# A change to a kernel

A Trainium2 kernel in raw Bass. Each change is traced through the code before it is run; then its result is given, and at the end why.

## The inputs

From the reference program:

~~~python
D_MODEL = 1024
BATCH = 1
SEQ = 512
DEPTH = 1
D_CONV = D_MODEL
CONV_K = 3
HEAD_DIM = 64
N_HEADS = D_MODEL // HEAD_DIM
N_KV_HEADS = 4
GROUP = N_HEADS // N_KV_HEADS
D_ATTN = N_HEADS * HEAD_DIM
D_KV = N_KV_HEADS * HEAD_DIM
WINDOW = 128
BLOCK = 128
ROPE_THETA = 10000.0
D_FF = 2816
N_MOD = 9
EPS = 1e-6
ADA_INIT = 0.5
NEG_INF = -1e30
IN_SPLITS = [D_CONV, D_CONV, D_CONV, D_ATTN, D_KV, D_KV, D_MODEL, D_MODEL]
IN_OFFSETS = [int(o) for o in np.cumsum(IN_SPLITS)[:-1]]
D_IN = int(sum(IN_SPLITS))
MEM_LEN = 256
MIX_WIDTH = D_MODEL
HGRN_WIDTH = MIX_WIDTH // 2
MLSTM_WIDTH = MIX_WIDTH - HGRN_WIDTH
HGRN_HEADS = 4
HGRN_HEAD_DIM = HGRN_WIDTH // HGRN_HEADS
MLSTM_HEADS = 4
MLSTM_HEAD_DIM = MLSTM_WIDTH // MLSTM_HEADS
CONV_WIDTH = 5
XATTN_HEADS = 4
XATTN_HEAD_DIM = D_MODEL // XATTN_HEADS
D_FF_2 = 4 * D_MODEL
CHUNK = 64
NORM_EPS = 1e-6
MLSTM_FGATE_BIAS = 3.0
D_IN_2 = 5 * HGRN_WIDTH + 4 * MLSTM_WIDTH + 4 * MLSTM_HEADS
_drawn_inputs = setup_inputs
def setup_inputs(seed=0):
    out = dict(first_inputs(seed))
    for name, value in second_inputs(seed + 1).items():
        if name != "x":
            out[name + "_2"] = value
    return out
def setup_inputs(seed=0):
    import zlib
    import numpy as np
    out = dict(_drawn_inputs(seed))
    spreads = {}
    factors = {'g_ffn1': 5.853,
     'sinks': 8.0,
     'g_ffn2': 6.203,
     'norm_xattn_2': 8.0,
     'norm_mem_2': 7.83,
     'hgrn_norm_2': 2.776,
     'mlstm_conv_b_2': 8.0,
     'mlstm_norm_2': 3.161,
     'norm_mlp_2': 6.451}
    for name, (base, spread) in spreads.items():
        noise = np.random.default_rng([zlib.crc32(name.encode()), seed]).standard_normal(out[name].shape)
        drawn = base * np.exp(spread * noise) if base else spread * noise
        out[name] = __import__('jax').numpy.asarray(drawn.astype(out[name].dtype))
    for name, factor in factors.items():
        out[name] = (out[name] * factor).astype(out[name].dtype)
    return out
~~~

## The kernel

This version passes the check below. Parts that the changes do not touch are left out, as marked.

~~~python
import math
from contextlib import ExitStack
import numpy as np
import concourse.bass as bass
from concourse import mybir
ALU = mybir.AluOpType
ACT = mybir.ActivationFunctionType
AX_X = mybir.AxisListType.X
F32 = mybir.dt.float32
F32R = mybir.dt.float32r
U8 = mybir.dt.uint8
P = 128
S = 512
D = 1024
DC = D // P
NB = S // P
EPS = 1e-6
N_MOD = 9
N_ADA = N_MOD * DC
FF = 2816
FF_PARTS = (8, 8, 6)
# ... lines 22 to 24 left out
MEM = 256
NH2 = 4
LEVELS = 7
# ... lines 28 to 32 left out
XATTN_SCALE = (D // NH2) ** -0.5
MLSTM_LOG_SCALE = -0.5 * math.log(P)
BIG = 1e30
V_FFN_LEN = 2 * (FF // P) + len(FF_PARTS) * DC
V_XK = 0
V_XV = V_XK + DC
V_FFN1 = V_XV + DC
V_MIX = V_FFN1 + V_FFN_LEN
V_CONV = V_MIX + 12
# ... lines 42 to 44 left out
V_FFN = (V_FFN1, V_WO + DC)
V_GATE = V_FFN[1] + V_FFN_LEN
V_HG = V_GATE + 1
V_ML = V_HG + 5 * NH2
V_WO2 = V_ML + 4 * NH2
V_XQ = V_WO2 + DC
V_XO = V_XQ + DC
V_MLP = V_XO + DC
V_END = V_MLP + 2 * MLP_PARTS * DC
# ... lines 54 to 76 stand in the diff
J_Y, J_O, J_M = 22, 30, 38
J_Y2, J_XO, J_MLP = 68, 76, 84
N_MEM, N_FFN1, N_MIX, N_FFN2, N_FINAL, N_XATTN, N_MLP, N_OUT, N_MIX2 = range(9)
GAIN = {N_FFN1: 0, N_MIX: 1, N_FFN2: 2, N_FINAL: 3, N_MIX2: 4, N_MEM: 5, N_XATTN: 6, N_MLP: 7, N_OUT: 8}
def columns(*names):
    at, where = 0, {}
# ... lines 83 to 86 left out
VEC, N_VEC = columns(("c", DC), ("b_ada", N_ADA), ("gain", 9 * DC), ("conv_w", 3 * DC), ("b_in", 36), ("b_gate", 2),
                     ("lb", 8), ("hgrn_g", NH2), ("mconv_w", 5 * DC), ("mconv_b", DC), ("mlstm_g", NH2),
                     ("sinks", N_Q))
CON, N_CON = columns(("ident", P), ("ones", P), ("rot", P), ("tri", 2 * P), ("win", 2 * P), ("sel", 8 * P))
SUM, NEG_MAX, SINK, DEN, RDEN, ROW_MAX = range(6)
def build(nc, x_in, mem_in, vec_in, con_in, rope_in, mask_in, w8_in, w6_in, out):
    with ExitStack() as ctx:
        def sb(name, shape, dt=F32):
            return ctx.enter_context(nc.sbuf_tensor(name, shape, dt))
        def sem(name):
            return ctx.enter_context(nc.semaphore(name))
        bank = [ctx.enter_context(nc.psum_tensor(f"bank{i}", [P, S], F32)) for i in range(8)]
        raw = [sb(f"raw{i}", [P, DC * P]) for i in range(4)]
# ... lines 100 to 102 left out
        hhi = sb("hhi", [P, DC, S], F32R)
        hlo = sb("hlo", [P, DC, S], F32R)
# ... lines 105 to 113 left out
        cact = sb("cact", [P, DC])
# ... lines 115 to 124 left out
        square = [sb(f"square{i}", [P, S]) for i in range(2)]
        square_sum = sb("square_sum", [P, S])
# ... lines 127 to 130 left out
        WORK = 16100
        work = sb("work", [P, WORK])
        at = [0]
        def place(*shape):
            n = int(np.prod(shape))
            assert at[0] + n <= WORK, (at, n)
            a = work[:, at[0]:at[0] + n]
            at[0] += n
            return a.rearrange("p (a b) -> p a b", b=shape[1]) if len(shape) == 2 else a
        qT = place(DC, S)
        kT = place(2, S)
        v_tok = place(NB, N_KV * HD)
        rope = place(2, S)
        conv_in = [place(S + 2) for _ in range(2)]
        conv_out = place(S)
        merged = place(DC, S)
        ada_acc = [merged[:, 0, i * P:(i + 1) * P] for i in range(4)]
        prob = [place(4, 2 * P) for _ in range(2)]
        probT = place(2, S)
        rope_a, rope_b = prob[0], prob[1]
        mask_f32 = qT[:, 0:4, :].rearrange("p a b -> p (a b)")[:, 0:2 * LEVELS * P]
        mask_f32 = mask_f32.rearrange("p (a b) -> p a b", b=P)
        at[0] = 0
        hg = [{n: place(S) for n in ("q", "f0", "k0", "f1", "k1", "g", "v")} for _ in range(2)]
        q_fwd = place(S)
        fprod = [place(S) for _ in range(2)]
# ... lines 157 to 159 left out
        fsq_sum, fsq = q_fwd, fprod
# ... lines 161 to 172 left out
        ml_h = (gate_in[1][:], square_sum[:])
# ... lines 174 to 178 left out
        mem_rstd = place(MEM)
        at[0] = 4 * S
        xk = place(DC, MEM)
        xv = place(2, D)
        xq = place(DC, S)
        x_prob = [place(4, 2 * P) for _ in range(2)]
        x_probT = place(2, S)
        at[0] = 25 * S
# ... lines 187 to 192 stand in the diff
        tri = con[:, CON["tri"]:CON["tri"] + 2 * P].rearrange("p (a b) -> p a b", b=P)
        win = con[:, CON["win"]:CON["win"] + 2 * P]
        def vcol(name, i=0, rows=P):
            return vec[0:rows, VEC[name] + i:VEC[name] + i + 1]
        def mod(kind, c):
            return mods[:, kind * DC + c:kind * DC + c + 1]
        SH = {N_FFN1: 0, N_MIX: 3, N_FFN2: 6}
        def shift(n, c):
            return mod(SH[n], c) if n in SH else zero_col[:, 0:1]
        small_in, con_landed, mask_landed = sem("small_in"), sem("con_landed"), sem("mask_landed")
        rope_in_s = sem("rope_landed")
        x_landed = sem("x_landed")
        mem_landed = sem("mem_landed")
        xvT_done, xv_done, kv_out, kv_in = sem("xvT_done"), sem("xv_done"), sem("kv_out"), sem("kv_in")
        landed = [sem(f"landed{i}") for i in range(4)]
        w_hi = sem("w_hi")
# ... lines 209 to 215 stand in the diff
        setup_a = sem("setup_a")
        mods_done = sem("mods_done")
        sq_done, sq_added, sum_done = sem("sq_done"), sem("sq_added"), sem("sum_done")
        rstd_ln, rstd_done = sem("rstd_ln"), sem("rstd_done")
        normed_done, h_hi, h_ready = sem("normed_done"), sem("h_hi"), sem("h_ready")
        op_src, op_hi, op_ready = sem("op_src"), sem("op_hi"), sem("op_ready")
        rot_done, rope_mul, rope_done = sem("rot_done"), sem("rope_mul"), sem("rope_done")
        vT_done, vtok_done = sem("vT_done"), sem("vtok_done")
        conv_step, pad_done = sem("conv_step"), sem("pad_done")
        score_done, masked, row_max, neg_max = sem("score_done"), sem("masked"), sem("row_max"), sem("neg_max")
        sink_sum, exp_done, den_done, rden_done = sem("sink_sum"), sem("exp_done"), sem("den_done"), sem("rden_done")
        prob_done, turned, turned_out = sem("prob_done"), sem("turned"), sem("turned_out")
        pv_done, pv_out, x_half = sem("pv_done"), sem("pv_out"), sem("x_half")
        gated = sem("gated")
        gate_chain, acol_done = sem("gate_chain"), sem("acol_done")
        sig_done, fk_done = sem("sig_done"), sem("fk_done")
        lev_done, lev_taken, decay, sc_taken = sem("lev_done"), sem("lev_taken"), sem("decay"), sem("sc_taken")
        o2_done, hsq_done, hsum_done, hln_done, hrs_done, hnorm_t = (
            sem("o2_done"), sem("hsq_done"), sem("hsum_done"), sem("hln_done"), sem("hrs_done"), sem("hnorm_t"))
        tap_done, qk_done = sem("tap_done"), sem("qk_done")
        rows_exp, rows_out, neg_m_in, em_in = sem("rows_exp"), sem("rows_out"), sem("neg_m_in"), sem("em_in")
        pair_done, dm_done, s_exp, s_done = sem("pair_done"), sem("dm_done"), sem("s_exp"), sem("s_done")
        nd_done, abs_done, ml_step = sem("nd_done"), sem("abs_done"), sem("ml_step")
        fsq_done, fsq_added, fsum_done, fr_ln, fr_done = (
            sem("fsq_done"), sem("fsq_added"), sem("fsum_done"), sem("fr_ln"), sem("fr_done"))
        unit_in = sem("unit_in")
        out_v, stored = sem("out_v"), sem("stored")
# ... lines 243 to 258 left out
        H_AT = {N_MEM: 0, N_FFN1: 8, N_MIX: 16, N_FFN2: 24, N_MIX2: 32, N_XATTN: 40, N_MLP: 48}
# ... lines 260 to 280 left out
        def unit_dst(v):
            if v < V_ML:
                h, k = divmod(v - V_HG, 5)
                s = hg[h % 2]
                return (s["q"], s["f0"], s["f1"], gate_in[0][:], s["g"])[k]
            h, k = divmod(v - V_ML, 4)
# ... lines 287 to 291 left out
            return view(t[:, (S // 2, 2 * S)[dr]:(S // 2, 2 * S)[dr] + 1], [S, 2], [1, S // 2])
        @block.sync
        def _(sp):
            sp.dma_start(vec[:], vec_in).then_inc(small_in, 16)
            def load(u, w, kc=DC):
# ... lines 297 to 331 stand in the diff
                if v1 - v0 >= 8:
                    with sp.Fori(1, (v1 - v0) // 4) as i:
                        for k in range(4):
                            sp.wait_ge(w_split, v0 + k - 3 + 4 * i)
                            load(raw_of(v0 + k), w0 + k + 4 * i, kc)
                for k in range((v1 - v0) // 4 * 4, v1 - v0):
                    load_at(raw_of(v0 + k), w0 + k, kc)
            down2 = V_FFN[1] + 60
            run(V_MIX, down2, row0)
            run(down2, V_GATE, DC, FF_PARTS[2])
            run(V_GATE, V_XQ, gate0)
            run(V_XQ, V_END, kv0 + 2 * DC)
            sp.wait_ge(stored, 16 * DC)
        @block.gpsimd
        def _(pool):
# ... lines 347 to 350 left out
            def gate_rows_out():
                pool.wait_ge(gate_chain, 14)
                pool.wait_ge(rows_exp, 2)
                for k in range(4):
                    at_ = 32 * k + NB * (k % 2)
                    pool.dma_start(rows_hbm[k], gate_rows[at_:at_ + NB, :]).then_inc(rows_out, 16)
                pool.wait_ge(rows_out, 64)
                for h in range(NH2):
                    if h == 0:
                        pool.wait_ge(op_src, NH2 - 1)
                    else:
                        pool.wait_ge(s_exp, NB * h)
                    pool.dma_start(neg_m, spread(0, h)).then_inc(neg_m_in, 16)
                    if h == 0:
                        pool.wait_ge(o2_done, NH2)
                    else:
                        pool.wait_ge(ml_step, ML_STEPS * h)
                    pool.dma_start(em, spread(2, h)).then_inc(em_in, 16)
# ... lines 369 to 390 stand in the diff
                        pool.wait_ge(sq_added, (DC - 2) * n + c - 1)
                    nc.gpsimd.tensor_tensor(square_sum[:, 0:w], square_sum[:, 0:w], square[c % 2][:, 0:w],
                                            ALU.add).then_inc(sq_added, 1)
                    if n == N_FINAL:
                        pool.wait_ge(fsq_done, c + 1)
# ... lines 396 to 401 stand in the diff
            def split(v, dv=0, u=None, du=0):
                kc = chunks_of(v)
                u = raw_of(v) if u is None else u
                act.wait_ge(landed[u % 4], 16 * (u // 4 + 1) + 16 * du)
                if v >= 2 or not isinstance(dv, int):
                    act.wait_ge(unit_done, v - 1 + 4 * dv)
                nc.scalar.activation(whi[v % 2][:, 0:kc * P], raw[u % 4][:, 0:kc * P], ACT.Copy).then_inc(w_hi, 1)
# ... lines 409 to 412 left out
            def norm_square(n, c):
# ... lines 414 to 417 left out
                if c > 2:
                    act.wait_ge(sq_added, (DC - 2) * n + c - 2)
                dst = square_sum if c == 0 else square[c % 2]
                nc.scalar.activation(dst[:, 0:w], norm_src(n, c), ACT.Square).then_inc(sq_done, 1)
# ... lines 422 to 426 left out
            def stats(n):
# ... lines 428 to 431 left out
                nc.scalar.activation(root, src, ACT.Ln, bias=eps_col[:, 0:1], scale=1.0 / D).then_inc(rstd_ln, 1)
# ... lines 433 to 439 left out
            def shifted_hi(n, c):
                act.wait_ge(normed_done, NORMED_AT[n] + c + 1)
                nc.scalar.activation(hhi[:, c, :], normed[c % 2][:], ACT.Identity, bias=shift(n, c)).then_inc(h_hi, 1)
# ... lines 443 to 453 left out
            def swiglu(f):
                base, j0 = V_FFN[f], J_FFN[f]
                for part, kc in enumerate(FF_PARTS):
                    v0, j1 = base + 24 * part, j0 + 8 * part
                    def body(i, last):
                        ru = 2 if f == 0 else 1
                        for k in range(2):
# ... lines 461 to 478 left out
                            nc.scalar.activation(ghi[:, g, :], opnd[k][:].unsqueeze(1), ACT.Copy).then_inc(op_hi, 1)
# ... lines 480 to 491 left out
            nc.scalar.activation(cact[:], vec[:, VEC["c"]:VEC["c"] + DC], ACT.Silu).then_inc(cact_ready, 1)
# ... lines 493 to 508 left out
            def turned_values(c):
                act.wait_ge(xvT_done, c + 1)
                nc.scalar.activation(xv[:, :, c * P:(c + 1) * P],
                                     bank[2 + c % 2][:, 0:MEM].rearrange("p (a b) -> p a b", b=P),
                                     ACT.Copy).then_inc(xv_done, 1)
# ... lines 514 to 522 left out
            act.wait_ge(kv_out, 32)
# ... lines 524 to 645 left out
            def group_unit(v):
                if v < V_ML:
                    h, k = divmod(v - V_HG, 5)
                    s = hg[h % 2]
                    col = (0, 4, 8, 12, 16)[k] + h
# ... lines 651 to 665 left out
                else:
                    h, k = divmod(v - V_ML, 4)
                    col = 20 + 4 * k + h
# ... lines 669 to 822 left out
            def mlp(i, last):
                for c in range(DC):
# ... lines 825 to 829 left out
                    act.wait_ge(op_ready, J_MLP + c - 1 + DC * i)
# ... lines 831 to 844 left out
            for c in range(DC):
                act.wait_ge(normed_done, NORMED_AT[N_OUT] + c + 1)
                act.dma_start(out[:, c, :], xT[:, c, :]).then_inc(stored, 16)
        @block.vector
        def _(dve):
            nxt = [0]
            def split(v, dv=0):
                kc = chunks_of(v)
                u = raw_of(v)
                dve.wait_ge(w_hi, v + 1 + 4 * dv)
                nc.vector.tensor_tensor(wlo[v % 2][:, 0:kc * P], raw[u % 4][:, 0:kc * P],
                                        whi[v % 2][:, 0:kc * P].bitcast(F32), ALU.subtract).then_inc(w_split, 1)
# ... lines 857 to 860 left out
            def stt(out_ap, in0, scalar, in1, op0, op1):
                return nc.vector.scalar_tensor_tensor(out=out_ap, in0=in0, scalar=scalar, in1=in1, op0=op0, op1=op1)
            def norm(n):
                dve.wait_ge(rstd_done, n + 1)
                for c in range(DC):
# ... lines 866 to 869 left out
                    else:
                        stt(xT[:, c, :], xT[:, c, :], gain_col(n, c), rstd[:], ALU.mult, ALU.mult).then_inc(normed_done, 1)
# ... lines 872 to 874 left out
            def norm_scale(n, c):
                dve.wait_ge(h_ready, H_AT[n] + max(c - 1, 0))
                stt(normed[c % 2][:], xT[:, c, :], gain_col(n, c), rstd[:], ALU.mult, ALU.mult).then_inc(normed_done, 1)
            def shifted_lo(n, c):
                dve.wait_ge(h_hi, H_AT[n] + c + 1)
                stt(hlo[:, c, :], normed[c % 2][:], shift(n, c), hhi[:, c, :].bitcast(F32), ALU.add,
                    ALU.subtract).then_inc(h_ready, 1)
            def scaled_lo(n, c):
                scale = fin_mix[:, 0, c:c + 1] if n == N_FINAL else gain_col(n, c)
                dve.wait_ge(h_hi, H_AT[N_MIX2 if n == N_FINAL else n] + c + 1)
                hi, lo = h_out(n, c)
                stt(lo, norm_src(n, c), scale, hi.bitcast(F32), ALU.mult, ALU.subtract).then_inc(h_ready, 1)
            def operand_lo(j, c, src=None, bufs=None):
                hi, lo = bufs or (ghi, glo)
                dve.wait_ge(op_hi, j + 1)
                nc.vector.tensor_tensor(lo[:, c, :], opnd[j % 2][:] if src is None else src,
                                        hi[:, c, :].bitcast(F32), ALU.subtract).then_inc(op_ready, 1)
            def residual(v, c, scale=None, dv=0):
                dve.wait_ge(unit_done, v + 1 + 4 * dv)
                if scale is None:
                    ins = nc.vector.tensor_tensor(xT[:, c, :], bank[v % 2][:], xT[:, c, :], ALU.add)
                else:
# ... lines 897 to 903 stand in the diff
                    dve.wait_ge(ada_done, a - 3 + da)
                for c in range(DC):
                    w = raw[u % 4][:, c * P:(c + 1) * P]
# ... lines 907 to 913 stand in the diff
                dve.wait_ge(ada_done, upto or a1)
                nc.vector.tensor_tensor(mods[:, a0:a1], bank[7][:, a0:a1], vec[:, VEC["b_ada"] + a0:VEC["b_ada"] + a1],
                                        ALU.add).then_inc(mods_done, 1)
            def swiglu(f):
                base, j0 = V_FFN[f], J_FFN[f]
                for part, kc in enumerate(FF_PARTS):
                    v0, j1 = base + 24 * part, j0 + 8 * part
                    def body(i, last):
                        for k in range(2):
                            v, j = v0 + 2 * k, j1 + k
                            split(v + 1, i)
                            if f == 0:
                                ada(ADA_PART[part] + 2 * k, 4 * i)
                            if k == 0:
                                split(v + 2, i)
                            elif not last:
# ... lines 930 to 932 left out
                            if f == 0:
                                ada(ADA_PART[part] + 2 * k + 1, 4 * i)
                            dve.wait_ge(evac[0], v // 2 + 1 + 2 * i)
                            dve.wait_ge(unit_done, v + 2 + 4 * i)
                            if j >= 2 or not isinstance(i, int) or i > 0:
                                dve.wait_ge(op_ready, j - 1 + 2 * i)
# ... lines 939 to 944 left out
                            nc.vector.tensor_tensor(glo[:, g, :], opnd[k][:].unsqueeze(1), ghi[:, g, :].bitcast(F32),
                                                    ALU.subtract).then_inc(op_ready, 1)
# ... lines 947 to 957 left out
                    for c in range(DC):
# ... lines 959 to 962 left out
                        if f == 1 and part == 2:
                            dve.wait_ge(evac[(v + c) % 2], (v + c) // 2 + 1)
                            if c > 2:
                                dve.wait_ge(fsq_added, c - 2)
                            stt(fsq_sum if c == 0 else fsq[c % 2], xT[:, c, :], fin_mix[:, 1, c:c + 1], xT[:, c, :],
                                ALU.mult, ALU.mult).then_inc(fsq_done, 1)
# ... lines 969 to 988 left out
            nc.vector.tensor_scalar(lbs[:, 1, :], lbs[:, 0, :], -1.0, 1.0, ALU.mult, ALU.add).then_inc(setup_v, 1)
            gain = vec[:, VEC["gain"]:VEC["gain"] + 9 * DC]
            nc.vector.tensor_copy(gscale[:], gain).then_inc(mods_done, 1)
            g_fin, g_mix2 = (gain[:, GAIN[n] * DC:(GAIN[n] + 1) * DC] for n in (N_FINAL, N_MIX2))
            nc.vector.tensor_tensor(fin_mix[:, 0, :], g_fin, g_mix2, ALU.mult)
# ... lines 994 to 1004 stand in the diff
                nc.vector.tensor_tensor(dst, bank[v % 2][:, 0:MEM], mem_rstd, ALU.mult).then_inc(evac[v % 2], 1)
# ... lines 1006 to 1011 stand in the diff
            dve.wait_ge(mods_done, 3)
            dve.wait_ge(rstd_done, N_FFN1 + 1)
            for c in range(DC):
                norm_scale(N_FFN1, c)
                if c >= 2:
                    dve.wait_ge(xvT_done, c - 1)
                kv_evac(V_XV + c, x_vT[c % 2])
                if c < DC - 1:
                    split(V_XV + c + 2)
                if c > 0:
                    shifted_lo(N_FFN1, c - 1)
            shifted_lo(N_FFN1, DC - 1)
            swiglu(0)
            dve.wait_ge(mods_done, 8)
            for n in (N_MIX, N_FFN2):
                k = SH[n] + 1
                g = slice(GAIN[n] * DC, (GAIN[n] + 1) * DC)
                stt(gscale[:, g], mods[:, k * DC:(k + 1) * DC], 1.0, gain[:, g], ALU.add, ALU.mult).then_inc(mods_done, 1)
            nc.vector.tensor_scalar(mods[:, 8 * DC:], mods[:, 8 * DC:], 0.5, None, ALU.mult).then_inc(mods_done, 1)
            dve.wait_ge(mods_done, 11)
            dve.wait_ge(mask_landed, 16)
            dve.wait_ge(con_landed, 16)
            nc.vector.tensor_tensor(level_mask[:], mask_f32[:, 0::2, :], mask_f32[:, 1::2, :], ALU.add).then_inc(pad_done, 1)
            nc.vector.tensor_scalar(tri, tri, BIG, -BIG, ALU.mult, ALU.add)
            norm(N_MIX)
            dve.wait_ge(kv_out, 32)
            for i in range(2):
                nc.vector.memset(conv_in[i][:, 0:2], 0.0).then_inc(pad_done, 1)
            dve.wait_ge(rope_in_s, 16)
            for j in range(10):
# ... lines 1042 to 1047 left out
                nc.vector.tensor_tensor(ra, gate_in[j % 2][:], rope[:, 0, :], ALU.mult).then_inc(rope_mul, 1)
                split_next(v + 1)
                dve.wait_ge(rot_done, j + 1)
                nc.vector.tensor_tensor(rb, bank[2 + j % 2][:], rope[:, 1, :], ALU.mult).then_inc(rope_mul, 1)
                dve.wait_ge(rope_mul, 2 * j + 2)
                dst = qT[:, j, :] if j < DC else kT[:, j - DC, :]
                nc.vector.tensor_tensor(dst, ra, rb, ALU.add).then_inc(rope_done, 1)
# ... lines 1055 to 1059 left out
            def softmax_first(i, S_, lo, sink, scale):
# ... lines 1061 to 1066 left out
                for a in range(2):
                    src = bank[2 + a][:].rearrange("p (h k) -> p h k", k=2 * P)[:, :, lo:]
                    dst = S_[p][:, 2 * a:2 * a + 2, lo:]
                    if sink:
                        mask = win[:, lo:].unsqueeze(1).to_broadcast([P, 2, 2 * P - lo])
                        stt(dst, src, scale, mask, ALU.mult, ALU.add).then_inc(masked, 1)
# ... lines 1073 to 1077 left out
                if sink:
# ... lines 1079 to 1082 left out
                    nc.vector.tensor_tensor(stat[:, p, SINK, :], stat[:, p, NEG_MAX, :],
                                            vec[:, VEC["sinks"] + 4 * g:VEC["sinks"] + 4 * g + 4],
                                            ALU.add).then_inc(sink_sum, 1)
# ... lines 1086 to 1088 left out
            def softmax_last(i, S_, lo, sink):
# ... lines 1090 to 1092 left out
                if sink:
                    nc.vector.tensor_tensor(stat[:, p, DEN, :], den, stat[:, p, SINK, :], ALU.add).then_inc(den_done, 1)
# ... lines 1095 to 1108 left out
            def conv_unit(v):
# ... lines 1110 to 1126 left out
                if k == 2:
                    dve.wait_ge(unit_done, v + 1)
                    dve.wait_ge(conv_step, 3 * c + 3)
                    dve.wait_ge(op_ready, J_Y + c - 1)
                    nc.vector.tensor_tensor(opnd[c % 2][:], bank[v % 2][:], conv_out, ALU.mult).then_inc(evac[v % 2], 1)
                    operand_lo(J_Y + c, c)
            def gate_unit(v, base):
                c, k = divmod(v - base, 2)
                split_next(v)
                if k == 1:
# ... lines 1137 to 1141 left out
                    else:
# ... lines 1143 to 1145 left out
                        nc.vector.tensor_tensor(merged[:, c, :], merged[:, c, :], conv_out, ALU.add).then_inc(gated, 1)
# ... lines 1147 to 1298 left out
            def steps(h):
# ... lines 1300 to 1309 left out
                nc.vector.tensor_tensor(ml_h[0], ml_h[0], ml_h[1], ALU.add).then_inc(ml_step, 1)
# ... lines 1311 to 1313 left out
            for h, units in unit_groups():
                s = hg[h % 2]
                for sl, v in enumerate(units):
                    if sl == 0:
                        dve.wait_ge(fk_done, 2 * h + 2)
                        dve.wait_ge(unit_in, 5 * h + 3)
                        nc.vector.tensor_tensor(normed[1][:], s["k0"], s["k1"], ALU.add).then_inc(decay, 1)
# ... lines 1321 to 1403 left out
            for c in range(DC + 4):
                if c < DC:
                    v = V_XQ + c
                    split_next(v)
                    dve.wait_ge(rstd_done, N_XATTN + 1)
# ... lines 1409 to 1425 left out
            def mlp(i, last):
                for c in range(DC):
# ... lines 1428 to 1433 left out
                    stt(gate_in[c % 2][:], bank[v % 2][:], 0.0, rstd[:], ALU.max, ALU.mult).then_inc(evac[v % 2], 1)
                    dve.wait_ge(op_hi, J_MLP + c + 1 + DC * i)
                    nc.vector.tensor_tensor(glo[:, c, :], opnd[c % 2][:], ghi[:, c, :].bitcast(F32),
                                            ALU.subtract).then_inc(op_ready, 1)
# ... lines 1438 to 1448 left out
        def _(pe):
            def unit(v, src, dv=0, n=S, first=None):
                kc = chunks_of(v)
                hi, lo = src
                pe.wait_ge(w_split, v + 1 + 4 * dv)
                if v >= 2 or not isinstance(dv, int):
                    pe.wait_ge(evac[v % 2], v // 2 + 2 * dv)
                wh, wl = whi[v % 2], wlo[v % 2]
                dst = bank[v % 2][:, 0:n]
                for c in range(kc):
                    if first is not None:
                        pe.wait_ge(first[0], first[1] + c + 1)
                    ws = slice(c * P, (c + 1) * P)
                    nc.tensor.matmul(dst, wh[:, ws], hi[:, c, :], start=c == 0, stop=False)
                    nc.tensor.matmul(dst, wh[:, ws], lo[:, c, :], start=False, stop=False)
                    ins = nc.tensor.matmul(dst, wl[:, ws], hi[:, c, :], start=False, stop=c == kc - 1)
                ins.then_inc(unit_done, 1)
            def unit_part(v, src, c0, c1, first=None):
# ... lines 1467 to 1471 left out
                for c in range(c0, c1):
                    if first is not None:
                        pe.wait_ge(first[0], first[1] + c + 1)
                    ws = slice(c * P, (c + 1) * P)
                    nc.tensor.matmul(dst[:], wh[:, ws], hi[:, c, :], start=c == 0, stop=False)
                    nc.tensor.matmul(dst[:], wh[:, ws], lo[:, c, :], start=False, stop=False)
                    ins = nc.tensor.matmul(dst[:], wl[:, ws], hi[:, c, :], start=False, stop=c == DC - 1)
                if c1 == DC:
# ... lines 1480 to 1488 stand in the diff
                pe.wait_ge(sq_added, (DC - 2) * (n + 1))
                nc.tensor.matmul(b, ones, square_sum[:, 0:width(n)], start=True, stop=False)
                pe.wait_ge(sq_done, DC * (n + 1))
                nc.tensor.matmul(b, ones, square[1][:, 0:width(n)], start=False, stop=True).then_inc(sum_done, 1)
            def swiglu(f):
                base, j0 = V_FFN[f], J_FFN[f]
                n = (N_FFN1, N_FFN2)[f]
                for part, kc in enumerate(FF_PARTS):
                    v0, j1, a0 = base + 24 * part, j0 + 8 * part, ADA_PART[part]
                    def body(i, first=None):
                        for k in range(4):
                            unit(v0 + k, H, i, first=first if k == 0 else None)
                            if first is not None and k == 0 and f == 0:
                                x_turn(DC - 1)
                            if f == 0 and (k >= 2 or not isinstance(i, int)):
                                ada(a0 + k - 2, 4 * i)
                    if f == 0:
                        pe.wait_ge(mods_done, (2, 6, 7)[part])
                    body(0, (h_ready, H_AT[n]) if part == 0 else None)
                    with pe.Fori(1, kc // 2) as i:
                        body(i)
                    if f == 0:
                        for a in range(a0 + 2 * kc - 2, a0 + 2 * kc):
                            ada(a)
                    for c in range(DC):
                        unit(v0 + 2 * kc + c, G, first=(op_ready, j1) if c == 0 else None)
# ... lines 1515 to 1524 stand in the diff
                v = V_XV + c
                pe.wait_ge(evac[v % 2], v // 2 + 1)
                if c >= 2:
                    pe.wait_ge(xv_done, c - 1)
                for b in range(2):
# ... lines 1530 to 1544 stand in the diff
                    x_turn(c - 1)
            swiglu(0)
            norm_sum(N_MIX)
            def rotate(j):
                v = V_MIX + j
                pe.wait_ge(evac[v % 2], v // 2 + 1)
# ... lines 1551 to 1557 left out
            for j in range(12):
                unit(V_MIX + j, H, first=(h_ready, H_AT[N_MIX]) if j == 0 else None)
                if 1 <= j <= 10:
                    rotate(j - 1)
                if j == 11:
                    v = V_MIX + 10
# ... lines 1564 to 1621 left out
            def gate_rows_of(dst, off):
                wh, wl = whi[V_GATE % 2], wlo[V_GATE % 2]
                for c in range(DC):
                    pe.wait_ge(h_ready, H_AT[N_MIX2] + c + 1)
# ... lines 1626 to 1633 left out
            pe.wait_ge(fsq_added, DC - 2)
            nc.tensor.matmul(bank[4][:], ones, fsq_sum, start=True, stop=False)
            pe.wait_ge(fsq_done, DC)
            nc.tensor.matmul(bank[4][:], ones, fsq[1], start=False, stop=True).then_inc(fsum_done, 1)
# ... lines 1638 to 1660 left out
            def hg_item(h, z):
# ... lines 1662 to 1692 left out
                else:
                    pe.wait_ge(decay, EVENTS * h + 4 + LEVELS)
                    dr, w = z - ITEMS + 2, S // 2
                    t0, a0 = (w, 0)[dr], (0, 2)[dr]
# ... lines 1697 to 1872 left out
def constants():
# ... lines 1874 to 1885 left out
    for base in (0, 32, 64, 96):
# ... lines 1887 to 1896 left out
    rope = np.stack([np.tile(np.cos(ang), (4, 1)), np.tile(np.sin(ang), (4, 1))], axis=1)
    return con, np.ascontiguousarray(rope, dtype=np.float32), mask
# ... lines 1899 to 1906 left out
def pack(a):
    heads = np.array([[4 * (2 * m + half) + j for half in range(2)] for m in range(2) for j in range(4)]).ravel()
    order = (heads[:, None] * HD + np.arange(HD)).ravel()
    def swiglu(w_gu, w_down):
        gu = in_turn(tiles(w_gu[:, :FF]), tiles(w_gu[:, FF:]))
        out, at = [], 0
        for kc in FF_PARTS:
# ... lines 1914 to 1916 left out
    ada = tiles(a["w_ada"][0])
    w8, w6 = [ada[:ADA_HEAD_N]], []
    for part, (gu, down) in enumerate(swiglu(a["w1_gu"][0], a["w1_down"][0])):
# ... lines 1920 to 1932 left out
    for gu, down in swiglu(a["w2_gu"][0], a["w2_down"][0]):
# ... lines 1934 to 1942 left out
    for part in range(MLP_PARTS):
# ... lines 1944 to 1960 left out
def kernel(**inputs):
# ... lines 1962 to 1964 left out
    con, rope, mask = constants()
# ... lines 1966 to 1974 left out
~~~

## The check

Each version is built for the chip and then run in the instruction-level simulator with its race detector on. The run must end, and the outputs must be finite and agree with the reference within bounds. A version can fail by a data race, a semaphore race, a deadlock, NaN or inf, wrong values, a read of memory that it has not written, or a refusal by the build. The simulator fills memory that was never written with NaN and refuses most reads of bytes that still belong to an earlier tile.

## Change 1, to the kernel above

~~~diff
--- before.py
+++ after.py
@@ -54,23 +54,22 @@
 ADA_HEAD_N = 2 * DC
 ADA_TAIL = 4
 ADA_PART = (16, 36, 56, 72)
-HEAD_N = ADA_HEAD_N + 2 * DC
+HEAD_PE, HEAD_SLOTS = 4, 6
+HEAD_V = (ADA_HEAD_N - HEAD_PE) // 2
 PART_LEN = 44
 def raw_of(v):
-    if v < V_XV:
-        return 3 * v + 2
     if v < V_FFN1:
-        return 2 * DC + v
+        return v
     if v >= V_MIX:
-        return v + N_ADA
+        return v + N_ADA - ADA_HEAD_N
     part = (v - V_FFN1) // 24
-    base, k, gu = HEAD_N + PART_LEN * part, v - V_FFN1 - 24 * part, 2 * FF_PARTS[part]
+    base, k, gu = V_FFN1 + PART_LEN * part, v - V_FFN1 - 24 * part, 2 * FF_PARTS[part]
     return base + 2 * k if k < gu + ADA_TAIL else base + gu + ADA_TAIL + k
 def raw_of_ada(a):
-    if a < ADA_HEAD_N:
-        return a // 2 * 3 + a % 2
     part = sum(a >= start for start in ADA_PART[1:])
-    return HEAD_N + PART_LEN * part + 2 * (a - ADA_PART[part]) + 1
+    return V_FFN1 + PART_LEN * part + 2 * (a - ADA_PART[part]) + 1
+def step_of(a):
+    return a - ADA_HEAD_N + HEAD_V
 def chunks_of(v):
     return FF_PARTS[2] if any(base + 60 <= v < base + V_FFN_LEN for base in V_FFN) else DC
 J_FFN = (0, 46)
@@ -187,6 +186,7 @@
         memT = place(DC, MEM)
         x_vT = [place(MEM) for _ in range(2)]
         kv_hbm = nc.dram_tensor("kv_hbm", (2, P, DC * MEM), F32)
+        head_tile = [work[:, i:i + D] for i in (0, 12 * S, 14 * S, 18 * S + 4, 20 * S + 4, 22 * S + 4)]
         ident = con[:, CON["ident"]:CON["ident"] + P]
         ones = con[:, CON["ones"]:CON["ones"] + P]
         rot = con[:, CON["rot"]:CON["rot"] + P]
@@ -209,7 +209,8 @@
         w_split = sem("w_split")
         unit_done = sem("unit_done")
         evac = [sem(f"evac{i}") for i in range(2)]
-        ada_step = sem("ada_step")
+        ada_step, pool_step = sem("ada_step"), sem("pool_step")
+        tile_landed = [sem(f"tile_landed{i}") for i in range(HEAD_SLOTS)]
         ada_done = sem("ada_done")
         cact_ready = sem("cact_ready")
         setup_v = sem("setup_v")
@@ -297,35 +298,40 @@
                 src = w8_in if kc == DC else w6_in
                 sp.dma_start(raw[u % 4][:, 0:kc * P], src[w]).then_inc(landed[u % 4], 16)
             user = {raw_of(v): (w_split, v + 1) for v in range(V_END)}
-            user |= {raw_of_ada(a): (ada_done, a + 1) for a in range(ADA_HEAD_N)}
-            user |= {raw_of_ada(a): (ada_step, DC * (a - ADA_HEAD_N + 1)) for a in range(ADA_HEAD_N, N_ADA)}
+            user |= {raw_of_ada(a): (ada_step, DC * (step_of(a) + 1)) for a in range(ADA_HEAD_N, N_ADA)}
             def load_at(u, w, kc=DC):
                 if u >= 4:
                     sp.wait_ge(*user[u - 4])
                 load(u, w, kc)
-            row0 = raw_of(V_MIX) - 3 * DC
+            row0 = raw_of(V_MIX) - DC
             gate0 = row0 + V_GATE - V_MIX - DC
             kv0 = gate0 + V_XQ - V_GATE
-            head = {raw_of(v): kv0 + v for v in range(V_FFN1)} | {raw_of_ada(a): a for a in range(ADA_HEAD_N)}
-            for u in range(HEAD_N):
-                load_at(u, head[u])
+            def load_tile(a):
+                b = a - HEAD_SLOTS
+                if 0 <= b:
+                    sp.wait_ge(ada_done, b + 1)
+                sp.dma_start(head_tile[a % HEAD_SLOTS], w8_in[a]).then_inc(tile_landed[a % HEAD_SLOTS], 16)
+            for v in range(V_FFN1):
+                load_at(v, kv0 + v)
+                if v < DC:
+                    load_tile(2 * v)
+                    load_tile(2 * v + 1)
             for part, kc in enumerate(FF_PARTS):
                 v0, a0 = V_FFN1 + 24 * part, ADA_PART[part]
                 u0 = raw_of(v0)
-                w0 = u0 - 2 * DC
                 for k in range(8):
-                    load_at(u0 + k, w0 + k)
+                    load_at(u0 + k, u0 + k)
                 with sp.Fori(1, kc // 2) as i:
                     for k in range(4):
                         sp.wait_ge(w_split, v0 + k - 1 + 4 * i)
-                        load(u0 + 2 * k, w0 + 2 * k + 8 * i)
-                        sp.wait_ge(ada_step, DC * (a0 - ADA_HEAD_N + k - 1) + 4 * DC * i)
-                        load(u0 + 2 * k + 1, w0 + 2 * k + 1 + 8 * i)
+                        load(u0 + 2 * k, u0 + 2 * k + 8 * i)
+                        sp.wait_ge(ada_step, DC * (step_of(a0) + k - 1) + 4 * DC * i)
+                        load(u0 + 2 * k + 1, u0 + 2 * k + 1 + 8 * i)
                 for c in range(DC):
                     u = raw_of(v0 + 2 * kc + c)
-                    load_at(u, u - 2 * DC if kc == DC else c, kc)
+                    load_at(u, u if kc == DC else c, kc)
                     if c < ADA_TAIL:
-                        load_at(u + 1, u + 1 - 2 * DC if kc == DC else w0 + 4 * kc + c)
+                        load_at(u + 1, u + 1 if kc == DC else u0 + 4 * kc + c)
             def run(v0, v1, w0, kc=DC):
                 for k in range(4):
                     load_at(raw_of(v0 + k), w0 + k, kc)
@@ -369,22 +375,8 @@
             def spread(k, h):
                 first = rows_hbm[k, h:h + 1, :]
                 return bass.AP(first.tensor, first.offset, [[0, P], [NB * S, 2], [1, S]])
-            for n in range(N_OUT + 1):
+            def add_squares(n):
                 w = width(n)
-                if n == N_MIX:
-                    for b in range(2):
-                        pool.wait_ge(evac[b], V_XV // 2)
-                    pool.dma_start(kv_hbm[0], xk.rearrange("p a b -> p (a b)")).then_inc(kv_out, 16)
-                    pool.dma_start(rope, rope_in).then_inc(rope_in_s, 16)
-                    pool.dma_start(mask_f32, mask_in).then_inc(mask_landed, 16)
-                    pool.wait_ge(xv_done, DC)
-                    pool.dma_start(kv_hbm[1], xv.rearrange("p a b -> p (a b)")).then_inc(kv_out, 16)
-                if n == N_XATTN:
-                    gate_rows_out()
-                    pool.wait_ge(kv_out, 32)
-                    pool.wait_ge(op_ready, J_Y2 + DC)
-                    pool.dma_start(xk.rearrange("p a b -> p (a b)"), kv_hbm[0]).then_inc(kv_in, 16)
-                    pool.dma_start(xv.rearrange("p a b -> p (a b)"), kv_hbm[1]).then_inc(kv_in, 16)
                 for c in range(1, DC - 1):
                     pool.wait_ge(sq_done, DC * n + c + 1)
                     if c > 1:
@@ -396,6 +388,43 @@
                         if c > 1:
                             pool.wait_ge(fsq_added, c - 1)
                         nc.gpsimd.tensor_tensor(fsq_sum, fsq_sum, fsq[c % 2], ALU.add).then_inc(fsq_added, 1)
+            def head_ada(j):
+                a = HEAD_PE + 2 * j + 1
+                s = a % HEAD_SLOTS
+                w = head_tile[s]
+                pool.wait_ge(tile_landed[s], 16 * (a // HEAD_SLOTS + 1))
+                by_chunk = w.rearrange("p (a b) -> p a b", b=P)
+                nc.gpsimd.tensor_tensor(by_chunk, by_chunk, cact[:].unsqueeze(2).to_broadcast([P, DC, P]),
+                                        ALU.mult).then_inc(pool_step, 1)
+                for k in range(3):
+                    n = D >> (k + 1)
+                    pool.wait_ge(pool_step, 4 * j + k + 1)
+                    nc.gpsimd.tensor_tensor(w[:, 0:n], w[:, 0:n], w[:, n:2 * n], ALU.add).then_inc(pool_step, 1)
+            pool.wait_ge(cact_ready, 1)
+            head_ada(0)
+            add_squares(N_MEM)
+            head_ada(1)
+            head_ada(2)
+            add_squares(N_FFN1)
+            for j in range(3, HEAD_V):
+                head_ada(j)
+            for n in range(N_MIX, N_OUT + 1):
+                if n == N_MIX:
+                    for b in range(2):
+                        pool.wait_ge(evac[b], V_XV // 2)
+                    pool.dma_start(kv_hbm[0], xk.rearrange("p a b -> p (a b)")).then_inc(kv_out, 16)
+                    pool.wait_ge(ada_done, ADA_HEAD_N)
+                    pool.dma_start(rope, rope_in).then_inc(rope_in_s, 16)
+                    pool.dma_start(mask_f32, mask_in).then_inc(mask_landed, 16)
+                    pool.wait_ge(xv_done, DC)
+                    pool.dma_start(kv_hbm[1], xv.rearrange("p a b -> p (a b)")).then_inc(kv_out, 16)
+                if n == N_XATTN:
+                    gate_rows_out()
+                    pool.wait_ge(kv_out, 32)
+                    pool.wait_ge(op_ready, J_Y2 + DC)
+                    pool.dma_start(xk.rearrange("p a b -> p (a b)"), kv_hbm[0]).then_inc(kv_in, 16)
+                    pool.dma_start(xv.rearrange("p a b -> p (a b)"), kv_hbm[1]).then_inc(kv_in, 16)
+                add_squares(n)
         @block.scalar
         def _(act):
             nxt = [0]
@@ -897,7 +926,7 @@
                     ins = stt(xT[:, c, :], bank[v % 2][:], scale, xT[:, c, :], ALU.mult, ALU.add)
                 ins.then_inc(evac[v % 2], 1)
             def ada(a, da=0):
-                u, acc = raw_of_ada(a), ada_acc[a % 4]
+                u, acc = raw_of_ada(a), ada_acc[step_of(a) % 4]
                 straight = isinstance(da, int)
                 dve.wait_ge(landed[u % 4], 16 * (u // 4 + 1) + 8 * da)
                 if a >= ADA_HEAD_N + 4 or not straight:
@@ -907,7 +936,7 @@
                     if c == 0:
                         ins = nc.vector.tensor_scalar(acc, w, cact[:, 0:1], None, ALU.mult)
                     else:
-                        dve.wait_ge(ada_step, DC * (a - ADA_HEAD_N) + c + DC * da)
+                        dve.wait_ge(ada_step, DC * step_of(a) + c + DC * da)
                         ins = stt(acc, w, cact[:, c:c + 1], acc, ALU.mult, ALU.add)
                     ins.then_inc(ada_step, 1)
             def take_mods(a0, a1, upto=None):
@@ -994,11 +1023,28 @@
             nc.vector.tensor_tensor(fin_mix[:, 1, :], g_fin, g_fin, ALU.mult).then_inc(setup_v, 1)
             dve.wait_ge(setup_v, 7)
             nc.vector.tensor_scalar(fin_mix[:, 1, :], fin_mix[:, 1, :], EPS, None, ALU.add).then_inc(setup_v, 1)
+            def head_ada(j):
+                a = HEAD_PE + 2 * j
+                s, acc = a % HEAD_SLOTS, ada_acc[j % 4]
+                dve.wait_ge(tile_landed[s], 16 * (a // HEAD_SLOTS + 1))
+                if j >= 4:
+                    dve.wait_ge(ada_done, a - 7)
+                for c in range(DC):
+                    w = head_tile[s][:, c * P:(c + 1) * P]
+                    if c == 0:
+                        ins = nc.vector.tensor_scalar(acc, w, cact[:, 0:1], None, ALU.mult)
+                    else:
+                        dve.wait_ge(ada_step, DC * j + c)
+                        ins = stt(acc, w, cact[:, c:c + 1], acc, ALU.mult, ALU.add)
+                    ins.then_inc(ada_step, 1)
+            dve.wait_ge(cact_ready, 1)
+            head_ada(0)
             split(V_XK)
             dve.wait_ge(mem_landed, 16)
             for c in range(DC):
                 scaled_lo(N_MEM, c)
             split(V_XK + 1)
+            head_ada(1)
             dve.wait_ge(rstd_done, N_MEM + 1)
             def kv_evac(v, dst):
                 dve.wait_ge(unit_done, v + 1)
@@ -1006,6 +1052,8 @@
             for c in range(DC):
                 kv_evac(V_XK + c, xk[:, c, :])
                 split(V_XK + c + 2)
+                if c < HEAD_V - 2:
+                    head_ada(c + 2)
             take_mods(0, ADA_HEAD_N)
             dve.wait_ge(mods_done, 2)
             stt(gscale[:, 0:DC], mods[:, DC:2 * DC], 1.0, gain[:, 0:DC], ALU.add, ALU.mult).then_inc(mods_done, 1)
@@ -1480,9 +1528,19 @@
                     ins.then_inc(unit_done, 1)
             H, G, M = (hhi, hlo), (ghi, glo), (mem_hi, mem_lo)
             def ada(a, da=0):
-                pe.wait_ge(ada_step, DC * (a - ADA_HEAD_N + 1) + DC * da)
+                if isinstance(da, int) and a < ADA_HEAD_N:
+                    j, on_pool = divmod(a - HEAD_PE, 2)
+                    if on_pool:
+                        pe.wait_ge(pool_step, 4 * (j + 1))
+                        acc = head_tile[a % HEAD_SLOTS][:, 0:P]
+                    else:
+                        pe.wait_ge(ada_step, DC * (j + 1))
+                        acc = ada_acc[j % 4]
+                else:
+                    pe.wait_ge(ada_step, DC * (step_of(a) + 1) + DC * da)
+                    acc = ada_acc[step_of(a) % 4]
                 col = slice(a + da, a + da + 1) if isinstance(da, int) else bass.ds(a + da, 1)
-                nc.tensor.matmul(bank[7][:, col], ada_acc[a % 4], ones[:, 0:1], start=True,
+                nc.tensor.matmul(bank[7][:, col], acc, ones[:, 0:1], start=True,
                                  stop=True).then_inc(ada_done, 1)
             def norm_sum(n):
                 b = bank[5 if n == N_FINAL else 4][:, 0:width(n)]
@@ -1515,10 +1573,9 @@
                         if f == 0 and 2 <= c < 2 + ADA_TAIL:
                             ada(ADA_PART[part + 1] - ADA_TAIL + c - 2)
             def ada_head(a):
-                u = raw_of_ada(a)
-                pe.wait_ge(landed[u % 4], 16 * (u // 4 + 1))
+                pe.wait_ge(tile_landed[a], 16)
                 for c in range(DC):
-                    ins = nc.tensor.matmul(bank[7][:, a:a + 1], raw[u % 4][:, c * P:(c + 1) * P], cact[:, c:c + 1],
+                    ins = nc.tensor.matmul(bank[7][:, a:a + 1], head_tile[a][:, c * P:(c + 1) * P], cact[:, c:c + 1],
                                            start=c == 0, stop=c == DC - 1)
                 ins.then_inc(ada_done, 1)
             def x_turn(c):
@@ -1530,15 +1587,18 @@
                     ins = nc.tensor.transpose(bank[2 + c % 2][:, b * P:(b + 1) * P], x_vT[c % 2][:, b * P:(b + 1) * P], ident)
                 ins.then_inc(xvT_done, 1)
             pe.wait_ge(cact_ready, 1)
-            for c in range(DC):
-                ada_head(2 * c)
-                ada_head(2 * c + 1)
-                if c == 1:
+            for a in range(HEAD_PE):
+                ada_head(a)
+            summed = ((), (4,), (5, 6), (7, 8), (9, 10), (11, 12), (13, 14), (15,))
+            for c in range(DC):
+                unit(V_XK + c, M, n=MEM, first=(h_ready, H_AT[N_MEM]) if c == 0 else None)
+                if c == 0:
                     pe.wait_ge(con_landed, 16)
                     norm_sum(N_MEM)
                 if c == 6:
                     norm_sum(N_FFN1)
-                unit(V_XK + c, M, n=MEM, first=(h_ready, H_AT[N_MEM]) if c == 0 else None)
+                for a in summed[c]:
+                    ada(a)
             for c in range(DC):
                 unit(V_XV + c, M, n=MEM)
                 if c > 0:
~~~

### Trace

1. The hunks in order.
- Constants: HEAD_N goes. HEAD_PE=4, HEAD_SLOTS=6 and HEAD_V=6 arrive, with new `raw_of`, `raw_of_ada` and `step_of`.
- `head_tile`: six 1024-column slots in `work`.
- Semaphores: `pool_step` and `tile_landed[0..5]`.
- SP: units 0..15 stay in the raw ring, ada tiles 0..15 go to the slots, and the row arithmetic is rewritten.
- Pool: `add_squares`, `head_ada`, and a new wait before the rope and mask loads.
- DVE: `ada` indexes by `step_of`; `head_ada` covers tiles 4, 6, .., 14.
- PE: `ada` chooses its operand, `ada_head` reads slots, and the K loop is reordered.

2. Are the raw indices consistent? V_FFN1=16, V_FFN_LEN=68 and V_MIX=84. `raw_of(V_MIX)`=84+72-16=140. The parts take 44+44+36=124, and 16+124=140 agrees. `row0`=140-8=132; before it was 156-24=132, so the DRAM rows stay. The first part has u0=16, formerly 32 with w0=16, so `u0 + k` names the same row. The tail `u0 + 4 * kc + c` equals the old `w0 + 4 * kc + c`. All indices shift by 16, so `u % 4` holds. `user[u-4]` exists for every u, because 0..15 are all units.

3. Do the slots overlap live bytes? With S=512, `rope` is 6144..7168, `conv_in` 7168..8196, `conv_out` up to 8708, and `merged` 8708..12804, with `ada_acc` at 8708..9220. The slots are 0..1024, 6144..7168, 7168..8192, 9220..10244, 10244..11268 and 11268..12292. `xk` is 2048..4096, `xv` 4096..6144 and `memT` starts at 12800. None of these head-phase buffers meets a slot. The places of `mem_rstd`, `mem_hi` and `mem_lo` are in left-out lines. `mask_f32` covers 0..1792 and was loaded while V evacuations still read `mem_rstd`, so the passing code keeps `mem_rstd` off slot 0's bytes.

4. Can rope or mask land on a live slot? Rope covers slot 1 and mask covers slot 0. Pool now has `pool.wait_ge(ada_done, ADA_HEAD_N)` before both. PE issues the sixteen tiles in order and waits on `ada_step` or `pool_step` before each summed one, so 16 means every reader has finished. DVE touches `conv_in` and `merged` only after `take_mods(0, ADA_HEAD_N)`, which waits for the same count.

5. Slot reuse: tile a waits `ada_done >= a-5`, so tile 6 waits for 1, tile 9 for 4 and tile 15 for 10. In-order PE completion, which the Trainium skill states in "TensorE: Matmul & The Clock Gate", makes that count mean tile a-6 is consumed. The landing waits are 16, 32 and, on slots 0 to 3, 48, and each next DMA starts only after the previous one was observed. That satisfies the warning in "DMA: Bandwidth & Descriptors" about two DMAs in flight sharing a semaphore.

6. The Pool arithmetic. The product fills 1024 columns; then n=512, 256 and 128 fold halves into columns 0..127, which is the sum over chunks. The matmul against `ones` then sums partitions. `pool_step` rises by 4 per tile. The inner waits are 4j+1, 4j+2 and 4j+3, each the preceding instruction, so the dependent adds are ordered. All operands are SBUF fp32, legal for Pool. PE waits for 4(j+1) and reads columns 0..127.

7. DVE counts. `head_ada(j)` adds 8 steps for j=0..5, so 48 in all. Tile 16 has step 6 and waits 48+c. The accumulator is j%4; j=4 (a=12) waits `ada_done >= 5`, meaning tile 4 is summed, and j=5 waits 7, meaning tile 6. Tiles 16..19 use accumulators 2, 3, 0 and 1 after `take_mods` saw 16.

8. The dynamic loop on PE has k=0, so a=14 with a register `da`. Does it fall into the head branch? `isinstance(da, int)` is false, so the else branch runs: step_of(14)=4, the wait is 40+32i, and at i=1 that is 72, the end of step 8 (tile 18). The accumulator is 4%4=0, and DVE's step 8 also uses 0. SP's loop wait at k=0, i=1 is 8*(6-1)+32=72, matching the occupant four loads back.

9. Deadlock in the head?
- SP runs v0 t0 t1, v1 t2 t3, v2 t4 t5, v3 t6 t7, v4 t8 t9, and so on.
- `head_ada(0)` on DVE needs t4, which is unblocked. `head_ada(1)` needs t6, so `ada_done` 1, from `ada_head(0)`.
- PE: unit 0, sum of MEM squares, unit 1, ada(4), unit 2, ada(5), ada(6), unit 3, ada(7), ada(8).
- DVE at c=1 needs t10 (`ada_done` 5): ada(4) follows unit 1, whose split is already issued.
- DVE at c=2 needs t12 (7): ada(6) follows unit 2, whose split, and the evacuation of unit 0 that it waits for, were at c=0. ada(5) needs `pool_step` 4.
- DVE at c=3 needs t14 (9): ada(8) follows unit 3, whose split was at c=1. ada(7) needs Pool's j=1, ahead of the FFN1 squares.
- The calls end at c=3, covering j=2..5.

10. ada(11) after unit 5 needs `pool_step` 16, behind `add_squares(N_FFN1)`. Can ACT supply those squares by then? The old PE ran `norm_sum(N_FFN1)` before unit 6, so all eight squares were reachable with six units done. ACT is unchanged and ada(11) sits at the same point. The raw loads ACT may want first, v6 and v7, need `ada_done` 6 and 8, both reached by unit 3. This closes.

11. `norm_sum(N_MEM)` stays after unit 0, but `norm_sum(N_FFN1)` moves from after unit 5 to after unit 6. Would ACT need its sum before splitting unit 6? Only if `stats(N_FFN1)` preceded `split(6)`; those ACT lines are left out. The printed DVE wants that rstd only after all K units, so nothing printed closes a cycle. This remains open.

12. PE operands. `ones` arrives with `con_landed`, awaited at c=0 before ada(4). `summed` lists 4..15 once each in order, and each bank 7 column is finished before the next starts, so a cleared written-bit harms no open group. Tile 15 needs `pool_step` 24, which is j=5, and t15 needs `ada_done` 10, from ada(9) after unit 4. Later bank 7 writes wait on DVE steps issued after `take_mods` in the queue.

13. Weighing: indices, counts, slot lifetimes and the head chain all close. The riskiest new access is the rope and mask load over slots 1 and 0, closed by `pool.wait_ge(ada_done, ADA_HEAD_N)`. Residual risk lies in the unseen ACT order around the moved sum and the unseen buffer places. A pass is forecast; a deadlock is the next likeliest outcome.

Verdict before the run: it passes the check (chance of passing: 80 in 100).

### Result

The version passed the check. It also gave the right result on a Trainium2 chip.

## Why change 1 passed

A near version was refused by the build:

~~~text
ValueError: I-710: Engine Pool is invalid for TensorScalarPtr instruction. Must be DVE. A scalar_tensor_tensor runs only on the Vector engine (DVE), and the compiler refuses the program. Use nc.vector.scalar_tensor_tensor
  line 2036, in kernel: build(nc, *args)
  line 357, in build: @block.gpsimd
  line 413, in _: head_ada(0)
  line 409, in head_ada: ins = nc.gpsimd.scalar_tensor_tensor(out=acc, in0=w, scalar=cact[:, c:c + 1], in1=acc, op0=ALU.mult,
~~~

From that version to this one (the hunks that bear on the fault; 4 others are left out):

~~~diff
--- before.py
+++ after.py
@@ -310,17 +309,12 @@
             def load_tile(a):
                 b = a - HEAD_SLOTS
-                if 0 <= b < HEAD_PE:
+                if 0 <= b:
                     sp.wait_ge(ada_done, b + 1)
-                elif b >= 0:
-                    j, on_pool = divmod(b - HEAD_PE, 2)
-                    sp.wait_ge(pool_step if on_pool else ada_step, DC * (j + 1))
                 sp.dma_start(head_tile[a % HEAD_SLOTS], w8_in[a]).then_inc(tile_landed[a % HEAD_SLOTS], 16)
             for v in range(V_FFN1):
                 load_at(v, kv0 + v)
-                if v < 4:
+                if v < DC:
                     load_tile(2 * v)
                     load_tile(2 * v + 1)
-                elif v < 12:
-                    load_tile(v + 4)
             for part, kc in enumerate(FF_PARTS):
                 v0, a0 = V_FFN1 + 24 * part, ADA_PART[part]
@@ -397,17 +391,14 @@
             def head_ada(j):
                 a = HEAD_PE + 2 * j + 1
-                s, acc = a % HEAD_SLOTS, pool_acc[j % 2]
+                s = a % HEAD_SLOTS
+                w = head_tile[s]
                 pool.wait_ge(tile_landed[s], 16 * (a // HEAD_SLOTS + 1))
-                if j >= 2:
-                    pool.wait_ge(ada_done, a - 3)
-                for c in range(DC):
-                    w = head_tile[s][:, c * P:(c + 1) * P]
-                    if c == 0:
-                        ins = nc.gpsimd.tensor_scalar(acc, w, cact[:, 0:1], None, ALU.mult)
-                    else:
-                        pool.wait_ge(pool_step, DC * j + c)
-                        ins = nc.gpsimd.scalar_tensor_tensor(out=acc, in0=w, scalar=cact[:, c:c + 1], in1=acc, op0=ALU.mult,
-                                                             op1=ALU.add)
-                    ins.then_inc(pool_step, 1)
+                by_chunk = w.rearrange("p (a b) -> p a b", b=P)
+                nc.gpsimd.tensor_tensor(by_chunk, by_chunk, cact[:].unsqueeze(2).to_broadcast([P, DC, P]),
+                                        ALU.mult).then_inc(pool_step, 1)
+                for k in range(3):
+                    n = D >> (k + 1)
+                    pool.wait_ge(pool_step, 4 * j + k + 1)
+                    nc.gpsimd.tensor_tensor(w[:, 0:n], w[:, 0:n], w[:, n:2 * n], ALU.add).then_inc(pool_step, 1)
             pool.wait_ge(cact_ready, 1)
             head_ada(0)
@@ -423,4 +414,5 @@
                         pool.wait_ge(evac[b], V_XV // 2)
                     pool.dma_start(kv_hbm[0], xk.rearrange("p a b -> p (a b)")).then_inc(kv_out, 16)
+                    pool.wait_ge(ada_done, ADA_HEAD_N)
                     pool.dma_start(rope, rope_in).then_inc(rope_in_s, 16)
                     pool.dma_start(mask_f32, mask_in).then_inc(mask_landed, 16)
~~~

It holds most narrowly in what Pool is asked to execute. `head_ada` on Pool must form a sum over eight chunks, each scaled by its own `cact` column. A multiply-accumulate with a per-partition scalar is the obvious form. The near version wrote it as `nc.gpsimd.scalar_tensor_tensor(...)`, and the build refused: "Engine Pool is invalid for TensorScalarPtr instruction. Must be DVE". The trace in the message points to `head_ada(0)`.

This version computes the same sum with `nc.gpsimd.tensor_tensor` alone. One multiply by `cact[:].unsqueeze(2).to_broadcast([P, DC, P])` covers 1024 columns, then three adds of widths 512, 256 and 128 fold them into `w[:, 0:P]`. The deciding rule, that `scalar_tensor_tensor` runs only on DVE, comes from the message. The Trainium skill's "GPSIMD Engine Reference" describes a tensor-tensor add on GPSIMD and bars PSUM, and every operand here is in SBUF.

The fold works in place, so the tile must live until PE has read it. `sp.wait_ge(ada_done, b + 1)` holds back the slot's next load. `pool.wait_ge(ada_done, ADA_HEAD_N)` holds back `rope` and `mask_f32`, which cover slots 1 and 0. What either wait's removal would do is not run.

The trace in hindsight. Step 6 decided it, though "legal for Pool" rests on operand placement and dtype and never asks whether the engine takes the instruction, which is the near version's fault.

Step 2 is false in "All indices shift by 16": that holds from V_XV on, but K units went from `3 * v + 2` to `v`, a shift of 2v+2, harmlessly.

Step 4 is false in "DVE touches `conv_in` and `merged` only after `take_mods(0, ADA_HEAD_N)`": `head_ada` writes `ada_acc`, which is `merged[:, 0, ...]`, columns 8708..9220, before it. No slot covers those columns.

Steps 3, 10 and 11 leaned on left-out placements or ACT order. The simulator pass settles the step 11 deadlock doubt and the overlap doubt in the simulator; the chip run gave right values.

To carry over. When per-partition scalar multiply-accumulate work moves from DVE to Pool, check that Pool accepts each instruction, not only its operands. If it is rewritten as an in-place fold, check that the tile's next load waits for the final reader.
